# A change to a kernel

A Trainium2 kernel in raw Bass. Each change is traced through the code before it is run; then its result is given, and at the end why.

## The inputs

From the reference program:

~~~python
D_MODEL = 1024
BATCH = 1
SEQ = 256
DEPTH = 1
DEC_BATCH = 8
DEC_SEQ = 1
PAST_LEN = 2048
PAGE_SIZE = 128
D_MIX = D_MODEL
D_ATTN = D_MIX // 2
D_CONV = D_MIX - D_ATTN
HEAD_DIM = 64
N_HEADS = D_ATTN // HEAD_DIM
CONV_W = 3
MOBA_BLOCK = 256
MOBA_TOPK = 3
D_FF = 2816
FFN_CONV_W = 3
Q_CHUNK = 16
LN_EPS = 1e-5
DEEPNORM_ALPHA = (2.0 * DEPTH) ** 0.25
DEEPNORM_BETA = (8.0 * DEPTH) ** -0.25
D_IN_PROJ = 3 * D_ATTN + 3 * D_CONV
SPLITS = (D_ATTN, 2 * D_ATTN, 3 * D_ATTN, 3 * D_ATTN + D_CONV, 3 * D_ATTN + 2 * D_CONV)
kernel_name = "hymba_moba_shortconv_convffn_deepnorm_step"
_drawn_inputs = setup_inputs
def setup_inputs(seed: int = 0) -> dict:
    key = jax.random.key(seed)
    ks = jax.random.split(key, 20)
    n_pages = PAST_LEN // PAGE_SIZE
    n_phys = (DEC_BATCH * n_pages * 5) // 4
    f32 = jnp.float32
    x_prompt = jax.random.normal(ks[0], (BATCH, SEQ, D_MODEL), f32)
    x_sample = jax.random.normal(ks[1], (DEC_BATCH, DEC_SEQ, D_MODEL), f32)
    cache_k = jax.random.normal(ks[2], (DEPTH, n_phys, PAGE_SIZE, N_HEADS, HEAD_DIM), f32)
    cache_v = jax.random.normal(ks[3], (DEPTH, n_phys, PAGE_SIZE, N_HEADS, HEAD_DIM), f32) * DEEPNORM_BETA
    state_conv = jax.random.normal(ks[4], (DEPTH, DEC_BATCH, CONV_W - 1, D_CONV), f32)
    state_ffn_conv = jax.random.normal(ks[5], (DEPTH, DEC_BATCH, FFN_CONV_W - 1, 2 * D_FF), f32) * DEEPNORM_BETA
    page_table = jax.random.permutation(ks[6], n_phys)[:DEC_BATCH * n_pages].reshape(DEC_BATCH, n_pages).astype(jnp.int32)
    col_scale = jnp.concatenate([jnp.ones((2 * D_ATTN,), f32), jnp.full((D_ATTN,), DEEPNORM_BETA, f32),
                                 jnp.ones((3 * D_CONV,), f32)])
    w_in = jax.random.normal(ks[7], (DEPTH, D_MODEL, D_IN_PROJ), f32) * D_MODEL ** -0.5 * col_scale
    w_conv = jax.random.normal(ks[8], (DEPTH, CONV_W, D_CONV), f32) * CONV_W ** -0.5
    w_out = jax.random.normal(ks[9], (DEPTH, D_MIX, D_MODEL), f32) * D_MIX ** -0.5 * DEEPNORM_BETA
    ln1_g = 1.0 + 0.02 * jax.random.normal(ks[10], (DEPTH, D_MODEL), f32)
    ln1_b = 0.02 * jax.random.normal(ks[11], (DEPTH, D_MODEL), f32)
    w_ffn_up = jax.random.normal(ks[12], (DEPTH, D_MODEL, 2 * D_FF), f32) * D_MODEL ** -0.5 * DEEPNORM_BETA
    w_ffn_conv = jax.random.normal(ks[13], (DEPTH, FFN_CONV_W, 2 * D_FF), f32) * FFN_CONV_W ** -0.5
    w_ffn_down = jax.random.normal(ks[14], (DEPTH, D_FF, D_MODEL), f32) * D_FF ** -0.5 * DEEPNORM_BETA
    ln2_g = 1.0 + 0.02 * jax.random.normal(ks[15], (DEPTH, D_MODEL), f32)
    ln2_b = 0.02 * jax.random.normal(ks[16], (DEPTH, D_MODEL), f32)
    return {"x_prompt": x_prompt, "x_sample": x_sample, "cache_k": cache_k, "cache_v": cache_v,
            "state_conv": state_conv, "state_ffn_conv": state_ffn_conv, "page_table": page_table,
            "w_in": w_in, "w_conv": w_conv, "w_out": w_out, "ln1_g": ln1_g, "ln1_b": ln1_b,
            "w_ffn_up": w_ffn_up, "w_ffn_conv": w_ffn_conv, "w_ffn_down": w_ffn_down,
            "ln2_g": ln2_g, "ln2_b": ln2_b}
def setup_inputs(seed=0):
    import zlib
    import numpy as np
    out = dict(_drawn_inputs(seed))
    spreads = {}
    factors = {'ln1_g': 7.962, 'ln1_b': 7.743, 'ln2_g': 8.131, 'ln2_b': 8.153}
    for name, (base, spread) in spreads.items():
        noise = np.random.default_rng([zlib.crc32(name.encode()), seed]).standard_normal(out[name].shape)
        drawn = base * np.exp(spread * noise) if base else spread * noise
        out[name] = __import__('jax').numpy.asarray(drawn.astype(out[name].dtype))
    for name, factor in factors.items():
        out[name] = (out[name] * factor).astype(out[name].dtype)
    return out
~~~

## The kernel

This version passes the check below. Parts that the changes do not touch are left out, as marked.

~~~python
from contextlib import ExitStack
import numpy as np
import concourse.bass as bass
from concourse import mybir
ALU = mybir.AluOpType
ACT = mybir.ActivationFunctionType
AX = mybir.AxisListType
F32 = mybir.dt.float32
F32R = mybir.dt.float32r
I32 = mybir.dt.int32
P = 128
D = 1024
KT = D // P
NPR = 256
NS = 8
R = NPR + NS
NH, DH = 8, 64
DA = NH * DH
NPAGE, PAGE = 16, 128
NBLK = 8
TOPK = 3
PAST = NPAGE * PAGE
FF = 2816
FT = FF // P
ALPHA = 2.0 ** 0.25
EPS = 1e-5
ZW = 2 + NPR + 3 * NS
UW = ZW - 2
TAIL = NPR - 2
NTAIL = R - TAIL
GP = 4
SLOTS = NPAGE // GP
GD = GP - 1
FAR = 1.0e30
BIG = -1.0e30
STATE_ROWS = 2 * NS
STACK = STATE_ROWS + 3
def build(nc, x_prompt, x_sample, cache_k, cache_v, state_conv, state_ffn_conv, page_table,
# ... lines 39 to 50 left out
    with ctx:
        def sb(name, shape, dt=F32):
            return ctx.enter_context(nc.sbuf_tensor(name, shape, dt))[:]
        def sem(name):
            return ctx.enter_context(nc.semaphore(name))
# ... lines 56 to 64 left out
        rows = sb("rows", [P, 2, D])
        srows = sb("srows", [P, D])
        stT = sb("stT", [P, 48, STACK])
        lnr = sb("lnr", [16, P])
        lnT = sb("lnT", [P, 16])
        xsP = sb("xsP", [P, KT, 32])
        attention_mem = nc.sbuf_base - KT * 32 * 4
        T = sb("T", [P, NS, NPAGE + 1, NH])
# ... lines 73 to 76 left out
        OM = sb("OM", [P, 2, DA])
# ... lines 78 to 89 left out
        KV = sb("KV", [P, SLOTS * GP * DA])
# ... lines 91 to 118 left out
        w2 = [KV[:, s * FT * P:(s + 1) * FT * P] for s in range(2)]
        Z = KV[:, 2 * FT * P:2 * FT * P + 4 * ZW].rearrange("p (s n) -> p s n", s=4)
        U = KV[:, 2 * FT * P + 4 * ZW:2 * FT * P + 8 * ZW].rearrange("p (s n) -> p s n", s=4)
        uprows = sb("uprows", [2 * FT, NTAIL, P])
        def at(name, offset, shape):
            return nc.alloc_sbuf_tensor_at(name, shape, F32R, offset=offset)[:]
        unit = FT * P * 4
        whi = [at("whi0", wring_mem, [P, FT * P]), at("whi1", attention_mem, [P, FT * P])]
        wlo = [at("wlo0", wring_mem + unit, [P, FT * P]), at("wlo1", attention_mem + unit, [P, FT * P])]
        x1h = at("x1h", attention_mem + 2 * unit, [P, KT, R])
        assert attention_mem + 2 * unit + KT * R * 4 <= attention_end
        x1l = at("x1l", qk_mem + FT * R * 4, [P, KT, R])
        fh = at("fh", zbuf_mem, [P, FT, R])
        fl = at("fl", qk_mem, [P, FT, R])
        ftmp = sb("ftmp", [P, 2, R])
        rT = xT
        x1T = catT
# ... lines 136 to 139 left out
        ps = ctx.enter_context(nc.psum_tensor("ps", [P, 8, 512], F32))[:]
# ... lines 141 to 163 left out
        s_kused, s_vused = sem("k_slot_used"), sem("v_slot_used")
# ... lines 165 to 190 left out
        s_b1, s_x1 = sem("x1_ps"), sem("x1_ready")
        s_wu = [sem(f"w_up_landed{i}") for i in range(2)]
        s_hi, s_lo = sem("weights_high"), sem("weights_low")
        s_x1h, s_x1l = sem("x1_high"), sem("x1_low")
        s_fh, s_fs = sem("f_high"), sem("f_split")
        s_u, s_uz = sem("up_product"), sem("up_copied")
        s_zs = sem("up_states")
        s_c1 = sem("conv_steps")
        s_cv = sem("up_convolved")
        s_si = sem("silu_ready")
        s_f = sem("f_ready")
        s_utps, s_ut = sem("up_tail_ps"), sem("up_tail_rows")
        s_wd = [sem(f"w_down_landed{i}") for i in range(2)]
        s_dn, s_r2 = sem("down_product"), sem("residual2")
# ... lines 205 to 208 left out
        def states(t, n):
            return t[:, n, 0:STATE_ROWS].rearrange("p (b k) -> p b k", k=2)
        def tap(t, n, k):
            return t[:, n, STATE_ROWS + k:STATE_ROWS + k + 1]
        def new_cols(z):
            return z[:, NPR + 4:ZW:3]
        block = ctx.enter_context(nc.Block())
        @block.sync
        def _(sp):
# ... lines 218 to 222 left out
            def page_ids(b, first=0, n=NPAGE):
                return nc.values_load_multi_w_load_instructions(
                    pt[0:1, bass.ds(b * NPAGE + first, n)], engines=[mybir.EngineType.SP],
                    min_val=0, max_val=n_phys - 1)[1]
            def load(pages, ids, dst, landed):
                for g in range(GP):
                    sp.dma_start(dst[:, g, :], pages[bass.ds(ids[g], 1)].rearrange("o t d -> (o t) d")).then_inc(landed, 16)
# ... lines 230 to 248 left out
            with sp.Fori(1, NS) as b:
                ids = page_ids(b)
                for s in range(SLOTS):
                    sp.wait_ge(s_kused, b * SLOTS + (s + 1 - SLOTS))
                    load(pages_k, ids[GP * s:], kv[:, s], s_kv[s])
            ids = page_ids(0)
# ... lines 255 to 258 left out
            for s in range(SLOTS):
                sp.wait_ge(s_kused, (NS - 1) * SLOTS + s + 1)
                load(pages_v, ids[GP * s:], kv[:, s], s_kv[s])
            with sp.Fori(1, NS // 2) as i:
                for odd in range(2):
                    ids = page_ids(2 * i + odd)
                    for s in range(SLOTS):
                        sp.wait_ge(s_vused, 8 * i + (4 * odd + s + 1 - 8))
                        load(pages_v, ids[GP * s:], values_in[odd][:, s], (s_ve, s_kv)[odd][s])
            sp.wait_ge(s_rowcp, 6)
            kvr = rows.rearrange("p r (w d) -> p r w d", w=2)
            for w, (dst, dsts) in enumerate(((k_prompt, k_sample), (v_prompt, v_sample))):
                sp.dma_start(dst[0, 0].rearrange("(r p) h d -> p r (h d)", p=P), kvr[:, :, w, :]).then_inc(s_kvo, 16)
                sp.dma_start(dsts[0].rearrange("b t h d -> (b t) (h d)"),
                             srows[0:NS, w * DA:(w + 1) * DA]).then_inc(s_kvo, 16)
            sp.wait_ge(s_vused, NS * SLOTS)
            sp.dma_start(g2, ln2_g[0].partition_broadcast(P)).then_inc(s_g2, 16)
            sp.dma_start(b2, ln2_b[0].partition_broadcast(P)).then_inc(s_g2, 16)
# ... lines 277 to 279 left out
            def load_up(u, s):
                half = w2[s][:, 0:KT * 2 * P].rearrange("p (k a n) -> p k a n", k=KT, a=2)
                for a in range(2):
                    sp.dma_start(half[:, :, a, :], wup[:, :, bass.ds(u * P + a * FF, P)]).then_inc(s_wu[s], 16)
            sp.wait_ge(s_vused, NS * SLOTS)
            for s in range(2):
                load_up(s, s)
            with sp.Fori(1, FT // 2) as j:
                for s in range(2):
                    sp.wait_ge(s_lo, 2 * j + (s - 1))
                    load_up(2 * j + s, s)
            for s in range(2):
                sp.wait_ge(s_lo, FT - 1 + s)
                sp.dma_start(w2[s].rearrange("p (k n) -> p k n", k=FT), wdown[:, :, s * P:(s + 1) * P]).then_inc(s_wd[s], 16)
            with sp.Fori(1, KT // 2) as j:
                for s in range(2):
                    sp.wait_ge(s_lo, 2 * j + (FT + s - 1))
                    sp.dma_start(w2[s].rearrange("p (k n) -> p k n", k=FT),
                                 wdown[:, :, bass.ds(j * 2 * P + s * P, P)]).then_inc(s_wd[s], 16)
            sp.wait_ge(s_ut, 3)
            sp.dma_start(ffn_conv_prompt[0, 0].rearrange("r (n f) -> n r f", f=P), uprows[:, 0:2, :]).then_inc(s_out, 16)
            sp.dma_start(ffn_conv_sample[0, :, 1, :].rearrange("b (n f) -> n b f", f=P), uprows[:, 2:NTAIL, :]).then_inc(s_out, 16)
            yp = y_prompt[0].rearrange("(r p) d -> p r d", p=P)
            for r in range(2):
                sp.wait_ge(s_y, r + 1)
                sp.dma_start(yp[:, r, :], rows[:, r, :]).then_inc(s_out, 16)
            sp.wait_ge(s_y, 3)
            sp.dma_start(y_sample.rearrange("b t d -> (b t) d"), srows[0:NS, :]).then_inc(s_out, 16)
            sp.wait_ge(s_kvo, 16 * 4)
            sp.wait_ge(s_out, 16 * 9)
        @block.gpsimd
        def _(pool):
            steps = 0
            def chain(ins):
                nonlocal steps
                steps += 1
                ins.then_inc(s_pool, 1)
                pool.wait_ge(s_pool, steps)
            nc.gpsimd.memset(xsP, 0.0).then_inc(s_pad, 1)
            nc.gpsimd.memset(ones, 1.0).then_inc(s_ones, 1)
            nc.gpsimd.memset(nhalf, -0.5).then_inc(s_zero, 1)
            nc.gpsimd.memset(Pw, 0.0).then_inc(s_zero, 1)
            nc.gpsimd.memset(cz[:, 0:2], 0.0).then_inc(s_zero, 1)
            pool.wait_ge(s_zero, 3)
            pool.wait_ge(s_std, 2)
            for t in range(4):
                pool.wait_ge(s_ze, 20 + t + 1)
                nc.gpsimd.tensor_tensor(zT[:, 20 + t, :], zT[:, 16 + t, :], zT[:, 20 + t, :], ALU.mult).then_inc(s_ch, 1)
            pool.wait_ge(s_ch, 4)
            for t in range(4):
                chain(nc.gpsimd.tensor_copy(cz[:, 2:2 + NPR], zT[:, 20 + t, 0:NPR]))
# ... lines 331 to 338 left out
                nc.gpsimd.tensor_tensor(catT[:, 4 + t, NPR:R], cu[:, NPR + 2:UW:3], zT[:, 12 + t, NPR:R],
                                        ALU.mult).then_inc(s_cvT, 1)
            pool.wait_ge(s_rowcp, 6)
            kvr = rows.rearrange("p r (w d) -> p r w d", w=2)
            with pool.Fori(0, 4) as t:
                nc.gpsimd.tensor_copy(stage[:, 0, :], zT[:, bass.ds(t, 1), 0:NPR].rearrange("p o n -> p (o n)")).then_inc(s_stg, 1)
                nc.gpsimd.tensor_copy(stage[:, 1, :], zT[:, bass.ds(t + 4, 1), 0:NPR].rearrange("p o n -> p (o n)")).then_inc(s_stg, 1)
                nc.gpsimd.tensor_copy(vstage, kvr[:, :, 1, bass.ds(t * P, P)]).then_inc(s_stg, 1)
                pool.wait_ge(s_ho, 2 * t + 2)
            pool.wait_ge(s_vused, NS * SLOTS)
            nc.gpsimd.memset(Z[:, :, 0:2], 0.0).then_inc(s_zs, 1)
            def deviations(first):
                for r in range(3):
                    n = P if r < 2 else NS
                    pool.wait_ge(s_var, first + r + 1)
                    chain(nc.gpsimd.tensor_scalar(mv[0:n, r, 1:2], mv[0:n, r, 1:2], EPS, None, ALU.add))
                    nc.gpsimd.tensor_tensor(rstd[0:n, r:r + 1], mv[0:n, r, 1:2], nhalf[0:n, :], ALU.pow).then_inc(s_rstd, 1)
            deviations(0)
            with pool.Fori(0, FT // 2) as j:
                for q in range(4):
                    pool.wait_ge(s_cv, 4 * j + (q + 1))
                    src = stT[:, bass.ds(2 * j + (q // 2 + q % 2 * FT), 1), 0:STATE_ROWS].rearrange("p o (b k) -> p (o b) k", k=2)
                    dst = Z[:, q, 2 + NPR:ZW].rearrange("p (b k) -> p b k", k=3)[:, :, 0:2]
                    nc.gpsimd.tensor_copy(dst, src).then_inc(s_zs, 1)
                    if q % 2:
                        s = q // 2
                        pool.wait_ge(s_f, 2 * j + (s + 1))
                        ht = fh[:, bass.ds(2 * j + s, 1), :].rearrange("p o n -> p (o n)")
                        nc.gpsimd.tensor_copy(ht, ftmp[:, s, :]).then_inc(s_fh, 1)
                        pool.wait_ge(s_fh, 2 * j + (s + 1))
                        nc.gpsimd.tensor_tensor(fl[:, bass.ds(2 * j + s, 1), :].rearrange("p o n -> p (o n)"),
                                                ftmp[:, s, :], ht, ALU.subtract).then_inc(s_fs, 1)
            deviations(3)
        @block.scalar
        def _(act):
            def load_win(c):
                act.dma_start(wring[:, c % 2, :].rearrange("p (k n) -> p k n", k=KT),
                              win[:, :, c * 512:(c + 1) * 512]).then_inc(s_win[c % 2], 16)
            load_win(0)
            for b in range(NS):
                if b == 2:
                    load_win(1)
                act.wait_ge(s_qbps, b + 1)
                nc.scalar.activation(qb[:, b, :], ps[:, 4 + b % 2, :], ACT.Copy).then_inc(s_qb, 1)
            def sum_products(b, s):
                act.wait_ge(s_kused, SLOTS * b + (s + 1))
                for g in range(GD, GP):
                    for h in range(NH):
                        x = prod[:, s % 2, g * DA + h * DH:g * DA + (h + 1) * DH]
                        dst = T[:, bass.ds(b, 1), GP * s + g, h:h + 1].rearrange("p o h -> p (o h)")
                        ins = nc.scalar.activation(x, x, ACT.Copy, accum_out=dst)
                ins.then_inc(s_reda, 1)
            sum_products(0, 0)
            sum_products(0, 1)
            act.wait_ge(s_stps, 1)
            nc.scalar.activation(stT[:, 0:24, :].rearrange("p n r -> p (n r)"), ps[:, 0, 0:24 * STACK], ACT.Copy).then_inc(s_std, 1)
            act.wait_ge(s_stps, 2)
            nc.scalar.activation(stT[:, 24:48, :].rearrange("p n r -> p (n r)"), ps[:, 1, 0:24 * STACK], ACT.Copy).then_inc(s_std, 1)
            for k in range(KT):
                act.wait_ge(s_xps, k + 1)
                nc.scalar.activation(xT[:, k, :], ps[:, (2 + k) % 4, 0:R], ACT.Copy).then_inc(s_xc, 1)
            def z_tile(n):
                act.wait_ge(s_z, n + 1)
                nc.scalar.activation(zT[:, n, :], ps[:, n % 4, 0:R], ACT.Copy).then_inc(s_ze, 1)
# ... lines 403 to 418 left out
            for n in range(6):
# ... lines 420 to 422 left out
                else:
                    nc.scalar.activation(srows[0:NS, (n - 4) * DA:(n - 3) * DA], ps[0:NS, n % 4, :], ACT.Copy).then_inc(s_rowcp, 1)
            def exponentials(x):
                act.wait_ge(s_sh, x + 1)
                nc.scalar.activation(T[:, 4 * x:4 * x + 4], T[:, 4 * x:4 * x + 4], ACT.Exp, scale=0.125).then_inc(s_ex, 1)
            exponentials(0)
            for i in range(SLOTS):
# ... lines 430 to 439 left out
                    for r, (a, b) in enumerate(((0, P), (P, 3 * P))):
                        nc.scalar.activation(hs[:, s, a:b], hs[:, s, a:b], ACT.Exp, bias=hst[:, s, 1, r:r + 1], scale=0.125,
                                             accum_out=hst[:, s, 2, r:r + 1]).then_inc(s_he, 1)
                for s in range(2):
                    act.wait_ge(s_htp, 2 * i + s + 1)
                    nc.scalar.activation(hT[:, s, :], ps[:, 1 + s, 0:3 * P], ACT.Copy).then_inc(s_ht, 1)
                act.wait_ge(s_ho, 2 * i + 2)
                nc.scalar.activation(catT[:, bass.ds(i, 1), 0:NPR].rearrange("p o n -> p (o n)"),
                                     ps[:, 3, 0:NPR], ACT.Copy).then_inc(s_hoc, 1)
                act.wait_ge(s_ot, i + 2)
                nc.scalar.activation(catT[:, 0:4, bass.ds(2 * i + NPR, 2)],
                                     ps[:, 0, 0:8].rearrange("p (t s) -> p t s", s=2), ACT.Copy).then_inc(s_otc, 1)
            for m in range(KT):
                act.wait_ge(s_b1, m + 1)
                nc.scalar.activation(x1T[:, m, :], ps[:, m % 4, 0:R], ACT.Identity, bias=lnT[:, 8 + m:9 + m],
                                     scale=lnT[:, m:m + 1]).then_inc(s_x1, 1)
            act.sem_inc(s_uz, 4)
            def up_high(u, s):
                act.wait_ge(s_wu[s], 16 * (u - s) + 32)
                nc.scalar.activation(whi[s][:, 0:KT * 2 * P], w2[s][:, 0:KT * 2 * P], ACT.Copy).then_inc(s_hi, 1)
            def down_high(m, s):
                act.wait_ge(s_wd[s], 8 * (m - s) + 16)
                nc.scalar.activation(whi[s], w2[s], ACT.Copy).then_inc(s_hi, 1)
            def up_unit(u, s):
                for a in range(2):
                    q = 2 * s + a
                    act.wait_ge(s_cv, 2 * u + (a + 1))
                    act.wait_ge(s_u, 2 * u + (a + 1))
                    bank = ps[:, q, :]
                    nc.scalar.activation(Z[:, q, 2:2 + NPR], bank[:, 0:NPR], ACT.Copy)
                    nc.scalar.activation(new_cols(Z[:, q, :]), bank[:, NPR:R], ACT.Copy)
                    nc.scalar.activation(uptail[:, :, bass.ds(u + a * FT, 1)].rearrange("p n o -> p (n o)"),
                                         bank[:, TAIL:R], ACT.Copy).then_inc(s_uz, 1)
                act.wait_ge(s_cv, 2 * u + (2 + 4))
                nc.scalar.activation(U[:, 2 * s, 0:UW], U[:, 2 * s, 0:UW], ACT.Silu).then_inc(s_si, 1)
            up_high(0, 0)
            up_high(1, 1)
            with act.Fori(0, FT // 2 - 1) as j:
                for s in range(2):
                    act.wait_ge(s_u, 4 * j + (2 * s + 2))
                    up_high(2 * j + (s + 2), s)
                    up_unit(2 * j + s, s)
            for s in range(2):
                act.wait_ge(s_u, 2 * (FT - 2 + s) + 2)
                down_high(s, s)
                up_unit(FT - 2 + s, s)
            for c in range(3):
                act.wait_ge(s_utps, c + 1)
                n = min(4, NTAIL - 4 * c)
                nc.scalar.activation(uprows[:, 4 * c:4 * c + n, :].rearrange("p r f -> p (r f)"),
                                     ps[0:2 * FT, 4 + c, 0:n * P], ACT.Copy).then_inc(s_ut, 1)
            with act.Fori(1, KT // 2) as j:
                for s in range(2):
                    act.wait_ge(s_dn, 2 * j + (s - 1))
                    down_high(2 * j + s, s)
        @block.vector
        def _(dve):
            steps = 0
            def chain(ins):
                nonlocal steps
                steps += 1
                ins.then_inc(s_dve, 1)
                dve.wait_ge(s_dve, steps)
# ... lines 503 to 507 left out
            q4 = qb.rearrange("p b (o d) -> p b o d", o=1)
            def token_scores(first, end):
                with dve.Fori(first, end) as b:
                    dve.wait_ge(s_qb, b + 1)
                    q = q4[:, bass.ds(b, 1)].rearrange("p b o d -> p (b o) d").to_broadcast([P, GP, DA])
                    for s0 in (0, 2):
                        for s in (s0, s0 + 1):
                            dve.wait_ge(s_kv[s], 16 * GP * b + 16 * GP)
                            dve.wait_ge(s_red, SLOTS * b + (s + 1))
                            dve.wait_ge(s_reda, SLOTS * b + (s + 1))
                            nc.vector.tensor_tensor(prod[:, s % 2, :].rearrange("p (g d) -> p g d", g=GP), kv[:, s], q,
                                                    ALU.mult).then_inc(s_kused, 1)
                        for s in (s0, s0 + 1):
                            dve.wait_ge(s_kused, SLOTS * b + (s + 1))
                            dst = T[:, bass.ds(b, 1), GP * s:GP * s + GD, :].rearrange("p o g h -> p (o g h)")
                            nc.vector.tensor_reduce(dst, prod[:, s % 2, 0:GD * DA].rearrange("p (m d) -> p m d", d=DH),
                                                    AX.X, ALU.add)\
                                .then_inc(s_red, 1)
            def softmax(x):
# ... lines 527 to 555 left out
                chain(nc.vector.tensor_reduce(m32, ps[0:32, 5, 0:P], AX.X, ALU.max))
                nc.vector.tensor_scalar(dg32, ident[0:32, 0:32], m32[:, 0:1], None, ALU.mult).then_inc(s_dg, 1)
                dve.wait_ge(s_mps, x + 1)
                mb = ps[:, 5, P:P + 32].rearrange("p (b o h) -> p b o h", b=4, o=1).to_broadcast([P, 4, NPAGE + 1, NH])
                nc.vector.tensor_tensor(Th, Th, mb, ALU.subtract).then_inc(s_sh, 1)
                dve.wait_ge(s_ex, x + 1)
                ow = Th[:, :, NPAGE, :]
# ... lines 563 to 573 left out
            dve.wait_ge(s_lnps, 1)
            nc.vector.tensor_copy(lnT, ps[:, 6, 0:16]).then_inc(s_lnT, 1)
            dve.wait_ge(s_ze, 8)
            chain(nc.vector.tensor_tensor(qkT, zT[:, 0:4, NPR:R], zT[:, 4:8, NPR:R], ALU.mult))
# ... lines 578 to 580 left out
            token_scores(3, NS - 1)
            dve.wait_ge(s_red, 2 + (NS - 1) * SLOTS)
            dve.wait_ge(s_reda, 2 + (NS - 1) * SLOTS)
            softmax(0)
            token_scores(NS - 1, NS)
            dve.wait_ge(s_reda, 2 + NS * SLOTS)
            rd = rden.rearrange("p x (b o h) -> p (x b) o h", b=4, o=1)
            dve.wait_ge(s_zero, 3)
            dve.sem_inc(s_om, 2)
            def sample_weights(i):
                for s in range(2):
                    nc.vector.tensor_tensor(Pw[:, s, :, 0:NH], T[:, bass.ds(2 * i + s, 1)].rearrange("p o g h -> p (o g) h"),
                                            rd[:, bass.ds(2 * i + s, 1)].rearrange("p b o h -> p (b o) h")
                                            .to_broadcast([P, NPAGE + 1, NH]), ALU.mult).then_inc(s_pw, 1)
            def masked_values(i, s):
                dve.wait_ge(s_vused, 8 * i + (4 * s + 4))
                nc.vector.tensor_tensor(OM[:, s, :], ps[:, 6 + s, :], diag, ALU.mult).then_inc(s_om, 1)
            def head_probabilities(i):
# ... lines 599 to 607 left out
                for s in range(2):
                    dve.wait_ge(s_hm, 2 * i + (s + 1))
                    nc.vector.tensor_scalar(hst[:, s, 1, :], hst[:, s, 0, :], -0.125, None, ALU.mult).then_inc(s_nm, 1)
                for s in range(2):
                    dve.wait_ge(s_he, 4 * i + (2 * s + 2))
# ... lines 613 to 623 left out
            with dve.Fori(1, 4) as i:
# ... lines 625 to 627 left out
                dve.wait_ge(s_htp, 2 * i)
                head_probabilities(i)
                masked_values(i, 1)
            def normalise(n, x, out, r, first):
                for c in range(2):
                    last = nc.vector.bn_stats(stats[0:n, r, c, :], x[:, c * 512:(c + 1) * 512])
                chain(last)
                nc.vector.bn_aggr(mv[0:n, r, :], stats[0:n, r, :, :]).then_inc(s_var, 1)
                dve.wait_ge(s_rstd, first + r + 1)
                return nc.vector.tensor_scalar(out, x, mv[0:n, r, 0:1], rstd[0:n, r:r + 1], ALU.subtract, ALU.mult)
            row_tiles = ((P, ps[:, 4:6, :], rows[:, 0, :]), (P, ps[:, 6:8, :], rows[:, 1, :]),
                         (NS, ps[0:NS, 2:4, :], srows[0:NS, :]))
            for m in range(KT):
                dve.wait_ge(s_mix, m + 1)
                nc.vector.scalar_tensor_tensor(rT[:, m, :], xT[:, m, :], ALPHA, ps[:, m % 4, 0:R], ALU.mult, ALU.add)\
                    .then_inc(s_r1, 1)
            dve.wait_ge(s_kvo, 64)
            for r, (n, x, out) in enumerate(row_tiles):
                dve.wait_ge(s_n1, r + 1)
                normalise(n, x.rearrange("p c n -> p (c n)"), out, r, 0).then_inc(s_xh1, 1)
            for m in range(KT):
                dve.wait_ge(s_x1, m + 1)
                nc.vector.tensor_copy(x1h[:, m, :], x1T[:, m, :]).then_inc(s_x1h, 1)
                dve.wait_ge(s_x1h, m + 1)
                nc.vector.tensor_tensor(x1l[:, m, :], x1T[:, m, :], x1h[:, m, :], ALU.subtract).then_inc(s_x1l, 1)
            def low(v, s, n):
                dve.wait_ge(s_hi, v + 1)
                nc.vector.tensor_tensor(wlo[s][:, 0:n], w2[s][:, 0:n], whi[s][:, 0:n], ALU.subtract).then_inc(s_lo, 1)
            dve.sem_inc(s_cv, 4)
            def up_unit(u, s):
                for a in range(2):
                    dve.wait_ge(s_zs, 2 * u + (a + 2))
                    dve.wait_ge(s_uz, 2 * u + (a + 1 + 4))
                for k in (2, 1, 0):
                    for a in range(2):
                        q = 2 * s + a
                        w = stT[:, bass.ds(u + a * FT, 1), STATE_ROWS + k:STATE_ROWS + k + 1].rearrange("p o k -> p (o k)")
                        if k == 2:
                            ins = nc.vector.tensor_scalar(U[:, q, 0:UW], Z[:, q, 2:ZW], w, None, ALU.mult)
                        else:
                            dve.wait_ge(s_c1, 4 * u + (2 * (1 - k) + a + 1))
                            ins = nc.vector.scalar_tensor_tensor(U[:, q, 0:UW], Z[:, q, k:k + UW], w, U[:, q, 0:UW],
                                                                 ALU.mult, ALU.add)
                        ins.then_inc(s_c1 if k else s_cv, 1)
                dve.wait_ge(s_si, u + 1)
                dve.wait_ge(s_fs, u + 1)
                nc.vector.tensor_tensor(ftmp[:, s, 0:NPR], U[:, 2 * s, 0:NPR], U[:, 2 * s + 1, 0:NPR], ALU.mult)
                nc.vector.tensor_tensor(ftmp[:, s, NPR:R], U[:, 2 * s, NPR + 2:UW:3], U[:, 2 * s + 1, NPR + 2:UW:3],
                                        ALU.mult).then_inc(s_f, 1)
            dve.sem_inc(s_fs, 2)
            for s in range(2):
                low(s, s, KT * 2 * P)
            with dve.Fori(0, FT // 2 - 1) as j:
                for s in range(2):
                    low(2 * j + (s + 2), s, KT * 2 * P)
                    up_unit(2 * j + s, s)
            for s in range(2):
                low(FT + s, s, FT * P)
                up_unit(FT - 2 + s, s)
            dve.sem_inc(s_r2, 2)
            def second_residual(m, s):
                dve.wait_ge(s_dn, m + 1)
                nc.vector.scalar_tensor_tensor(rT[:, bass.ds(m, 1), :].rearrange("p o n -> p (o n)"),
                                               x1T[:, bass.ds(m, 1), :].rearrange("p o n -> p (o n)"),
                                               ALPHA, ps[:, s, 0:R], ALU.mult, ALU.add).then_inc(s_r2, 1)
            with dve.Fori(0, KT // 2 - 1) as j:
                for s in range(2):
                    low(2 * j + (FT + s + 2), s, FT * P)
                    second_residual(2 * j + s, s)
            for s in range(2):
                second_residual(KT - 2 + s, s)
# ... lines 699 to 705 left out
        def _(pe):
            def product(out, lhs, rhs, first=True, last=True):
                n = len(lhs)
                for k in range(n):
                    ins = nc.tensor.matmul(out, lhs[k], rhs[k], start=first and k == 0, stop=last and k == n - 1)
                return ins
            def turn(out, in_, n=P):
                return nc.tensor.transpose(out, in_, ident[0:n, 0:n])
            pe.wait_ge(s_id, 16)
# ... lines 715 to 727 left out
            for b in range(NS):
                if b >= 2:
                    pe.wait_ge(s_qb, b - 1)
                nc.tensor.matmul(ps[:, 4 + b % 2, :], sel[:, b:b + 1].to_broadcast([P, P]), qs,
                                 start=True, stop=True).then_inc(s_qbps, 1)
            pe.wait_ge(s_stack, 64)
            for n in range(48):
# ... lines 735 to 738 left out
            for k in range(KT):
# ... lines 740 to 743 left out
                for r in range(2):
                    turn(ps[:, (2 + k) % 4, r * P:(r + 1) * P], rows[:, r, k * P:(k + 1) * P])
                turn(ps[:, (2 + k) % 4, NPR:R], srows[0:NS, k * P:(k + 1) * P], NS).then_inc(s_xps, 1)
            pe.wait_ge(s_xc, KT)
            x_tiles = [xT[:, k, :] for k in range(KT)]
            def chunk(c):
                w = wring[:, c % 2, :].rearrange("p (k n) -> p k n", k=KT)
                pe.wait_ge(s_win[c % 2], 16 * (c // 2 + 1))
                for i in range(4):
                    n = 4 * c + i
                    if n >= 4:
                        pe.wait_ge(s_ze, n - 3)
                    product(ps[:, n % 4, 0:R], [w[:, k, i * P:(i + 1) * P] for k in range(KT)], x_tiles).then_inc(s_z, 1)
# ... lines 757 to 759 left out
            pe.wait_ge(s_xsP, 1)
            turn(ps[:, 6, 0:16], lnr, 16).then_inc(s_lnps, 1)
            for c in range(2, 5):
                chunk(c)
# ... lines 764 to 779 left out
            def gate_sums(x):
                pe.wait_ge(s_ownT, 4)
                pe.wait_ge(s_red, 16 * (x + 1) + 2)
                pe.wait_ge(s_reda, 16 * (x + 1) + 2)
                nc.tensor.matmul(ps[:, 4, :], ones, T[:, 4 * x:4 * x + 4, 0:NPAGE, :].rearrange("p b g h -> p b (g h)"),
                                 start=True, stop=True).then_inc(s_gps, 1)
            def softmax_sums(x):
                pe.wait_ge(s_pm, x + 1)
                turn(ps[0:32, 5, 0:P], smax).then_inc(s_pmps, 1)
                pe.wait_ge(s_dg, x + 1)
                nc.tensor.matmul(ps[:, 5, P:P + 32], ones[0:32, :], dg32, start=True, stop=True).then_inc(s_mps, 1)
                pe.wait_ge(s_sm, x + 1)
                nc.tensor.matmul(ps[:, 5, 160:192], ones, msum, start=True, stop=True).then_inc(s_dps, 1)
            gate_sums(0)
            softmax_sums(0)
# ... lines 795 to 803 left out
            def values(i, s):
                pe.wait_ge(s_pw, 2 * i + (s + 1))
                pe.wait_ge(s_om, 2 * i + (s + 1))
                for sl in range(SLOTS):
# ... lines 808 to 814 left out
                    if sl == SLOTS - 1:
                        ins = nc.tensor.matmul(ps[0:32, 6 + s, :], Pw[0:NS, s, NPAGE, :], srows[0:NS, DA:2 * DA],
                                               start=False, stop=True)
                    ins.then_inc(s_vused, 1)
            def head_scores(i):
                pe.wait_ge(s_stg, 3 * i + 3)
                for s in range(2):
                    h = slice(64 * s, 64 * s + 64)
                    nc.tensor.matmul(ps[:, 4 + s, 0:P], stage[h, 0, 0:P], stage[h, 1, 0:P], start=True, stop=True)
                    nc.tensor.matmul(ps[:, 4 + s, P:3 * P], stage[h, 0, P:NPR], stage[h, 1, :], start=True, stop=True)\
                        .then_inc(s_sc, 1)
            def outputs(i):
# ... lines 827 to 831 left out
                for s in range(2):
# ... lines 833 to 835 left out
                    nc.tensor.matmul(out, v[0], hT[:, s, 0:NPR], start=True, stop=False)
                    nc.tensor.matmul(out[:, P:NPR], v[1], hT[:, s, NPR:3 * P], start=False, stop=True).then_inc(s_ho, 1)
                pe.wait_ge(s_otc, i + 1)
                for s in range(2):
# ... lines 840 to 865 left out
            def to_rows(done):
                for bank, c0, n in ((4, 0, P), (6, P, P), (2, NPR, NS)):
                    for m in range(KT):
                        ins = turn(ps[0:n, bank + m // 4, m % 4 * P:(m % 4 + 1) * P], rT[:, m, c0:c0 + n])
                    ins.then_inc(done, 1)
            pe.wait_ge(s_r1, KT)
            to_rows(s_n1)
            for r in range(3):
                pe.wait_ge(s_xh1, r + 1)
            for m in range(KT):
                if m >= 4:
                    pe.wait_ge(s_x1, m - 3)
                for r in range(2):
                    turn(ps[:, m % 4, r * P:(r + 1) * P], rows[:, r, m * P:(m + 1) * P])
                turn(ps[:, m % 4, NPR:R], srows[0:NS, m * P:(m + 1) * P], NS).then_inc(s_b1, 1)
            def split_product(out, wh, wl, xh, xl):
                n = len(wh)
                for k in range(n):
                    nc.tensor.matmul(out, wh[k], xh[k], start=k == 0, stop=False)
                    nc.tensor.matmul(out, wh[k], xl[k], start=False, stop=False)
                    ins = nc.tensor.matmul(out, wl[k], xh[k], start=False, stop=k == n - 1)
                return ins
            pe.wait_ge(s_x1l, KT)
            with pe.Fori(0, FT // 2) as j:
                for s in range(2):
                    wh, wl = (w[s][:, 0:KT * 2 * P].rearrange("p (k a n) -> p k a n", k=KT, a=2) for w in (whi, wlo))
                    pe.wait_ge(s_lo, 2 * j + (s + 1))
                    for a in range(2):
                        pe.wait_ge(s_uz, 4 * j + (2 * s + a + 1))
                        split_product(ps[:, 2 * s + a, 0:R], [wh[:, k, a, :] for k in range(KT)],
                                      [wl[:, k, a, :] for k in range(KT)], [x1h[:, k, :] for k in range(KT)],
                                      [x1l[:, k, :] for k in range(KT)]).then_inc(s_u, 1)
            pe.wait_ge(s_uz, 4 + 2 * FT)
            for r in range(NTAIL):
                ins = turn(ps[0:2 * FT, 4 + r // 4, r % 4 * P:(r % 4 + 1) * P], uptail[:, r, :])
                if r % 4 == 3 or r == NTAIL - 1:
                    ins.then_inc(s_utps, 1)
            pe.wait_ge(s_fs, FT + 2)
            with pe.Fori(0, KT // 2) as j:
                for s in range(2):
                    wh, wl = (w[s].rearrange("p (k n) -> p k n", k=FT) for w in (whi, wlo))
                    pe.wait_ge(s_lo, 2 * j + (FT + s + 1))
                    pe.wait_ge(s_r2, 2 * j + (s + 1))
                    split_product(ps[:, s, 0:R], [wh[:, k, :] for k in range(FT)], [wl[:, k, :] for k in range(FT)],
                                  [fh[:, k, :] for k in range(FT)], [fl[:, k, :] for k in range(FT)]).then_inc(s_dn, 1)
            pe.wait_ge(s_r2, 2 + KT)
            pe.wait_ge(s_ut, 3)
            to_rows(s_n2)
def constants():
    h = np.arange(1, NH + 1, dtype=np.float64)
    sl = (-8.0 * 2.0 ** (-8.0 * h / NH)).astype(np.float32)
    tok = np.arange(P)
    past = PAST - (np.arange(NPAGE)[None, :] * PAGE + tok[:, None])
    k = np.arange(P)
    d00 = tok[:, None] - k[None, :]
    own = np.where(d00 >= 0, d00, FAR)
    diag = np.zeros((P, NH, DH), np.float32)
# ... lines 923 to 938 left out
_INS = ["x_prompt", "x_sample", "cache_k", "cache_v", "state_conv", "state_ffn_conv", "page_table",
        "w_in", "w_conv", "w_out", "ln1_g", "ln1_b", "w_ffn_up", "w_ffn_conv", "w_ffn_down", "ln2_g", "ln2_b"]
_OUTS = [(1, NPR, D), (NS, 1, D), (1, 1, NPR, NH, DH), (1, 1, NPR, NH, DH), (1, 1, 2, DA), (1, 1, 2, 2 * FF),
         (1, NS, 1, NH, DH), (1, NS, 1, NH, DH), (1, NS, 2, DA), (1, NS, 2, 2 * FF)]
def kernel(**inputs):
# ... lines 944 to 949 left out
    for name, a in given.items():
        arrays[f"in_{name}"] = a
        args.append(nc.dram_tensor(f"in_{name}", a.shape, mybir.dt.from_np(a.dtype), kind="ExternalInput").ap())
    for i, shape in enumerate(_OUTS):
        args.append(nc.dram_tensor(f"out_{i}", shape, F32, kind="ExternalOutput").ap())
# ... lines 955 to 958 left out
~~~

## The check

Each version is built for the chip and then run in the instruction-level simulator with its race detector on. The run must end, and the outputs must be finite and agree with the reference within bounds. A version can fail by a data race, a semaphore race, a deadlock, NaN or inf, wrong values, a read of memory that it has not written, or a refusal by the build. The simulator fills memory that was never written with NaN and refuses most reads of bytes that still belong to an earlier tile.

## Change 1, to the kernel above

~~~diff
--- before.py
+++ after.py
@@ -354,20 +354,27 @@
                     chain(nc.gpsimd.tensor_scalar(mv[0:n, r, 1:2], mv[0:n, r, 1:2], EPS, None, ALU.add))
                     nc.gpsimd.tensor_tensor(rstd[0:n, r:r + 1], mv[0:n, r, 1:2], nhalf[0:n, :], ALU.pow).then_inc(s_rstd, 1)
             deviations(0)
-            with pool.Fori(0, FT // 2) as j:
-                for q in range(4):
-                    pool.wait_ge(s_cv, 4 * j + (q + 1))
-                    src = stT[:, bass.ds(2 * j + (q // 2 + q % 2 * FT), 1), 0:STATE_ROWS].rearrange("p o (b k) -> p (o b) k", k=2)
-                    dst = Z[:, q, 2 + NPR:ZW].rearrange("p (b k) -> p b k", k=3)[:, :, 0:2]
+            def unit_states(u, s):
+                for a in range(2):
+                    pool.wait_ge(s_cv, 2 * u + (a + 1))
+                    src = stT[:, bass.ds(u + a * FT, 1), 0:STATE_ROWS].rearrange("p o (b k) -> p (o b) k", k=2)
+                    dst = Z[:, 2 * s + a, 2 + NPR:ZW].rearrange("p (b k) -> p b k", k=3)[:, :, 0:2]
                     nc.gpsimd.tensor_copy(dst, src).then_inc(s_zs, 1)
-                    if q % 2:
-                        s = q // 2
-                        pool.wait_ge(s_f, 2 * j + (s + 1))
-                        ht = fh[:, bass.ds(2 * j + s, 1), :].rearrange("p o n -> p (o n)")
-                        nc.gpsimd.tensor_copy(ht, ftmp[:, s, :]).then_inc(s_fh, 1)
-                        pool.wait_ge(s_fh, 2 * j + (s + 1))
-                        nc.gpsimd.tensor_tensor(fl[:, bass.ds(2 * j + s, 1), :].rearrange("p o n -> p (o n)"),
-                                                ftmp[:, s, :], ht, ALU.subtract).then_inc(s_fs, 1)
+            def split_f(u, s):
+                pool.wait_ge(s_f, u + 1)
+                ht = fh[:, bass.ds(u, 1), :].rearrange("p o n -> p (o n)")
+                nc.gpsimd.tensor_copy(ht, ftmp[:, s, :]).then_inc(s_fh, 1)
+                pool.wait_ge(s_fh, u + 1)
+                nc.gpsimd.tensor_tensor(fl[:, bass.ds(u, 1), :].rearrange("p o n -> p (o n)"),
+                                        ftmp[:, s, :], ht, ALU.subtract).then_inc(s_fs, 1)
+            for s in range(2):
+                unit_states(s, s)
+            with pool.Fori(0, FT // 2 - 1) as j:
+                for s in range(2):
+                    split_f(2 * j + s, s)
+                    unit_states(2 * j + (s + 2), s)
+            for s in range(2):
+                split_f(FT - 2 + s, s)
             deviations(3)
         @block.scalar
         def _(act):
@@ -449,17 +456,20 @@
                 act.wait_ge(s_ot, i + 2)
                 nc.scalar.activation(catT[:, 0:4, bass.ds(2 * i + NPR, 2)],
                                      ps[:, 0, 0:8].rearrange("p (t s) -> p t s", s=2), ACT.Copy).then_inc(s_otc, 1)
-            for m in range(KT):
-                act.wait_ge(s_b1, m + 1)
-                nc.scalar.activation(x1T[:, m, :], ps[:, m % 4, 0:R], ACT.Identity, bias=lnT[:, 8 + m:9 + m],
-                                     scale=lnT[:, m:m + 1]).then_inc(s_x1, 1)
-            act.sem_inc(s_uz, 4)
             def up_high(u, s):
                 act.wait_ge(s_wu[s], 16 * (u - s) + 32)
                 nc.scalar.activation(whi[s][:, 0:KT * 2 * P], w2[s][:, 0:KT * 2 * P], ACT.Copy).then_inc(s_hi, 1)
             def down_high(m, s):
                 act.wait_ge(s_wd[s], 8 * (m - s) + 16)
                 nc.scalar.activation(whi[s], w2[s], ACT.Copy).then_inc(s_hi, 1)
+            act.wait_ge(s_vused, NS * SLOTS)
+            up_high(0, 0)
+            up_high(1, 1)
+            for m in range(KT):
+                act.wait_ge(s_b1, m + 1)
+                nc.scalar.activation(x1T[:, m, :], ps[:, m % 4, 0:R], ACT.Identity, bias=lnT[:, 8 + m:9 + m],
+                                     scale=lnT[:, m:m + 1]).then_inc(s_x1, 1)
+            act.sem_inc(s_uz, 4)
             def up_unit(u, s):
                 for a in range(2):
                     q = 2 * s + a
@@ -470,19 +480,24 @@
                     nc.scalar.activation(new_cols(Z[:, q, :]), bank[:, NPR:R], ACT.Copy)
                     nc.scalar.activation(uptail[:, :, bass.ds(u + a * FT, 1)].rearrange("p n o -> p (n o)"),
                                          bank[:, TAIL:R], ACT.Copy).then_inc(s_uz, 1)
+            def silu(u, s):
                 act.wait_ge(s_cv, 2 * u + (2 + 4))
                 nc.scalar.activation(U[:, 2 * s, 0:UW], U[:, 2 * s, 0:UW], ACT.Silu).then_inc(s_si, 1)
-            up_high(0, 0)
-            up_high(1, 1)
-            with act.Fori(0, FT // 2 - 1) as j:
-                for s in range(2):
-                    act.wait_ge(s_u, 4 * j + (2 * s + 2))
-                    up_high(2 * j + (s + 2), s)
-                    up_unit(2 * j + s, s)
-            for s in range(2):
-                act.wait_ge(s_u, 2 * (FT - 2 + s) + 2)
-                down_high(s, s)
-                up_unit(FT - 2 + s, s)
+            def period(u, s, high, *unit):
+                act.wait_ge(s_u, 2 * u + 2)
+                high(*unit, s)
+                silu(u - 1, 1 - s)
+                up_unit(u, s)
+            act.wait_ge(s_u, 2)
+            up_high(2, 0)
+            up_unit(0, 0)
+            with act.Fori(0, FT // 2 - 2) as j:
+                period(2 * j + 1, 1, up_high, 2 * j + 3)
+                period(2 * j + 2, 0, up_high, 2 * j + 4)
+            period(FT - 3, 1, up_high, FT - 1)
+            period(FT - 2, 0, down_high, 0)
+            period(FT - 1, 1, down_high, 1)
+            silu(FT - 1, 1)
             for c in range(3):
                 act.wait_ge(s_utps, c + 1)
                 n = min(4, NTAIL - 4 * c)
@@ -637,7 +652,12 @@
                 return nc.vector.tensor_scalar(out, x, mv[0:n, r, 0:1], rstd[0:n, r:r + 1], ALU.subtract, ALU.mult)
             row_tiles = ((P, ps[:, 4:6, :], rows[:, 0, :]), (P, ps[:, 6:8, :], rows[:, 1, :]),
                          (NS, ps[0:NS, 2:4, :], srows[0:NS, :]))
+            def low(v, s, n):
+                dve.wait_ge(s_hi, v + 1)
+                nc.vector.tensor_tensor(wlo[s][:, 0:n], w2[s][:, 0:n], whi[s][:, 0:n], ALU.subtract).then_inc(s_lo, 1)
             for m in range(KT):
+                if m >= 4 and m < 6:
+                    low(m - 4, m - 4, KT * 2 * P)
                 dve.wait_ge(s_mix, m + 1)
                 nc.vector.scalar_tensor_tensor(rT[:, m, :], xT[:, m, :], ALPHA, ps[:, m % 4, 0:R], ALU.mult, ALU.add)\
                     .then_inc(s_r1, 1)
@@ -650,9 +670,6 @@
                 nc.vector.tensor_copy(x1h[:, m, :], x1T[:, m, :]).then_inc(s_x1h, 1)
                 dve.wait_ge(s_x1h, m + 1)
                 nc.vector.tensor_tensor(x1l[:, m, :], x1T[:, m, :], x1h[:, m, :], ALU.subtract).then_inc(s_x1l, 1)
-            def low(v, s, n):
-                dve.wait_ge(s_hi, v + 1)
-                nc.vector.tensor_tensor(wlo[s][:, 0:n], w2[s][:, 0:n], whi[s][:, 0:n], ALU.subtract).then_inc(s_lo, 1)
             dve.sem_inc(s_cv, 4)
             def up_unit(u, s):
                 for a in range(2):
@@ -669,21 +686,28 @@
                             ins = nc.vector.scalar_tensor_tensor(U[:, q, 0:UW], Z[:, q, k:k + UW], w, U[:, q, 0:UW],
                                                                  ALU.mult, ALU.add)
                         ins.then_inc(s_c1 if k else s_cv, 1)
+            def gated(u, s):
                 dve.wait_ge(s_si, u + 1)
                 dve.wait_ge(s_fs, u + 1)
                 nc.vector.tensor_tensor(ftmp[:, s, 0:NPR], U[:, 2 * s, 0:NPR], U[:, 2 * s + 1, 0:NPR], ALU.mult)
                 nc.vector.tensor_tensor(ftmp[:, s, NPR:R], U[:, 2 * s, NPR + 2:UW:3], U[:, 2 * s + 1, NPR + 2:UW:3],
                                         ALU.mult).then_inc(s_f, 1)
             dve.sem_inc(s_fs, 2)
-            for s in range(2):
-                low(s, s, KT * 2 * P)
-            with dve.Fori(0, FT // 2 - 1) as j:
-                for s in range(2):
-                    low(2 * j + (s + 2), s, KT * 2 * P)
-                    up_unit(2 * j + s, s)
-            for s in range(2):
-                low(FT + s, s, FT * P)
-                up_unit(FT - 2 + s, s)
+            def period(u, s, v, n):
+                low(v, s, n)
+                gated(u - 1, 1 - s)
+                up_unit(u, s)
+            low(2, 0, KT * 2 * P)
+            up_unit(0, 0)
+            with dve.Fori(0, FT // 2 - 2) as j:
+                period(2 * j + 1, 1, 2 * j + 3, KT * 2 * P)
+                period(2 * j + 2, 0, 2 * j + 4, KT * 2 * P)
+            period(FT - 3, 1, FT - 1, KT * 2 * P)
+            period(FT - 2, 0, FT, FT * P)
+            gated(FT - 2, 0)
+            up_unit(FT - 1, 1)
+            gated(FT - 1, 1)
+            low(FT + 1, 1, FT * P)
             dve.sem_inc(s_r2, 2)
             def second_residual(m, s):
                 dve.wait_ge(s_dn, m + 1)
@@ -878,36 +902,45 @@
                 for r in range(2):
                     turn(ps[:, m % 4, r * P:(r + 1) * P], rows[:, r, m * P:(m + 1) * P])
                 turn(ps[:, m % 4, NPR:R], srows[0:NS, m * P:(m + 1) * P], NS).then_inc(s_b1, 1)
-            def split_product(out, wh, wl, xh, xl):
+            def split_product(out, wh, wl, xh, xl, ready=None, credits=0):
                 n = len(wh)
                 for k in range(n):
+                    if ready is not None:
+                        pe.wait_ge(ready, k + 1 + credits)
                     nc.tensor.matmul(out, wh[k], xh[k], start=k == 0, stop=False)
                     nc.tensor.matmul(out, wh[k], xl[k], start=False, stop=False)
                     ins = nc.tensor.matmul(out, wl[k], xh[k], start=False, stop=k == n - 1)
                 return ins
-            pe.wait_ge(s_x1l, KT)
-            with pe.Fori(0, FT // 2) as j:
-                for s in range(2):
-                    wh, wl = (w[s][:, 0:KT * 2 * P].rearrange("p (k a n) -> p k a n", k=KT, a=2) for w in (whi, wlo))
-                    pe.wait_ge(s_lo, 2 * j + (s + 1))
-                    for a in range(2):
-                        pe.wait_ge(s_uz, 4 * j + (2 * s + a + 1))
-                        split_product(ps[:, 2 * s + a, 0:R], [wh[:, k, a, :] for k in range(KT)],
-                                      [wl[:, k, a, :] for k in range(KT)], [x1h[:, k, :] for k in range(KT)],
-                                      [x1l[:, k, :] for k in range(KT)]).then_inc(s_u, 1)
+            def up_tiles(u, s, first=False):
+                wh, wl = (w[s][:, 0:KT * 2 * P].rearrange("p (k a n) -> p k a n", k=KT, a=2) for w in (whi, wlo))
+                pe.wait_ge(s_lo, u + 1)
+                for a in range(2):
+                    pe.wait_ge(s_uz, 2 * u + (a + 1))
+                    split_product(ps[:, 2 * s + a, 0:R], [wh[:, k, a, :] for k in range(KT)],
+                                  [wl[:, k, a, :] for k in range(KT)], [x1h[:, k, :] for k in range(KT)],
+                                  [x1l[:, k, :] for k in range(KT)], s_x1l if first and a == 0 else None).then_inc(s_u, 1)
+            up_tiles(0, 0, first=True)
+            up_tiles(1, 1)
+            with pe.Fori(1, FT // 2) as j:
+                for s in range(2):
+                    up_tiles(2 * j + s, s)
+            def down_tile(m, s, ready=None, credits=0):
+                wh, wl = (w[s].rearrange("p (k n) -> p k n", k=FT) for w in (whi, wlo))
+                pe.wait_ge(s_lo, m + (FT + 1))
+                pe.wait_ge(s_r2, m + 1)
+                split_product(ps[:, s, 0:R], [wh[:, k, :] for k in range(FT)], [wl[:, k, :] for k in range(FT)],
+                              [fh[:, k, :] for k in range(FT)], [fl[:, k, :] for k in range(FT)], ready, credits)\
+                    .then_inc(s_dn, 1)
             pe.wait_ge(s_uz, 4 + 2 * FT)
+            down_tile(0, 0, s_fs, 2)
             for r in range(NTAIL):
                 ins = turn(ps[0:2 * FT, 4 + r // 4, r % 4 * P:(r % 4 + 1) * P], uptail[:, r, :])
                 if r % 4 == 3 or r == NTAIL - 1:
                     ins.then_inc(s_utps, 1)
-            pe.wait_ge(s_fs, FT + 2)
-            with pe.Fori(0, KT // 2) as j:
-                for s in range(2):
-                    wh, wl = (w[s].rearrange("p (k n) -> p k n", k=FT) for w in (whi, wlo))
-                    pe.wait_ge(s_lo, 2 * j + (FT + s + 1))
-                    pe.wait_ge(s_r2, 2 * j + (s + 1))
-                    split_product(ps[:, s, 0:R], [wh[:, k, :] for k in range(FT)], [wl[:, k, :] for k in range(FT)],
-                                  [fh[:, k, :] for k in range(FT)], [fl[:, k, :] for k in range(FT)]).then_inc(s_dn, 1)
+            down_tile(1, 1)
+            with pe.Fori(1, KT // 2) as j:
+                for s in range(2):
+                    down_tile(2 * j + s, s)
             pe.wait_ge(s_r2, 2 + KT)
             pe.wait_ge(s_ut, 3)
             to_rows(s_n2)
~~~

### Trace

1. The hunks, in order.
- Pool: the loop becomes `unit_states` (stT, Z; s_cv, s_zs) and `split_f` (ftmp, fh, fl; s_f, s_fh, s_fs), with states two units ahead.
- ACT: `up_high(0,0)` and `up_high(1,1)` (whi0, whi1) move ahead of the x1T loop, behind a new s_vused wait. `sem_inc(s_uz, 4)` stays after the loop.
- ACT: `silu` is split out and runs one unit late inside `period`.
- DVE: `low(0)` and `low(1)` (wlo0, wlo1) move into the residual loop at m = 4, 5.
- DVE: `gated` is split out and delayed. `low(FT+1)` goes last.
- PE: `pe.wait_ge(s_x1l, KT)` and `pe.wait_ge(s_fs, FT + 2)` are removed and replaced by per-k waits. `down_tile(0)` moves before the tail transposes (banks 4 to 6).

2. Early `up_high` and `low`. Each writes 2048 × 4 = 8192 bytes: whi0 at wring_mem, whi1 at attention_mem (over xsP, T and later tensors), wlo one unit of 11264 bytes higher. Are the old readers finished? ACT has waited s_vused ≥ 32, s_ho ≥ 8 and `s_ot` before these copies. T's reader `sample_weights` reaches s_vused through s_pw. What else occupies wring and the attention region at this point is in left-out lines and is not judged. The w2 source is covered by s_wu[s] ≥ 32, and SP issues those loads after s_vused ≥ 32. `low(0)` waits s_hi ≥ 1 and `low(1)` s_hi ≥ 2, matching the two copies. The operands are the same as before, all in SBUF.

3. Pool counts. s_cv starts with 4 credits, so unit u's convolution brings it to 2u+5 and 2u+6. `unit_states(u)` waits 2u+a+1, which is unit u−2's last read of Z slot 2s+a.
- u = 0, 1 wait 1 to 4, the credits.
- u = 10 waits 21, 22, from unit 8.
- u = 21 waits 43, 44, from unit 19.
The loop j = 0..9 gives states 2..21 and splits 0..19; the tail gives splits 20, 21. s_zs reaches 2u+a+2 after the memset's 1, the value DVE waits for. The counts agree.

4. ACT counts. The prologue does `up_high(2)` after s_u ≥ 2. The loop j = 0..8 covers u = 1..18 with highs 3..20. Then come period 19 (high 21), period 20 (`down_high(0)`), period 21 (`down_high(1)`) and `silu(21)`. s_hi therefore counts v+1 in order up to 24. Each overwrite of whi[s] follows `act.wait_ge(s_u, 2 * u + 2)`, TensorE's last read of it. `silu(u−1)` waits s_cv ≥ 2u+4, unit u−1's second convolution, and uses slot 1−s, the right parity.

5. DVE counts. `low(v)` runs in order 0, 1, 2, 3..20, 21, 22, 23. The overwrite of wlo[s] is ordered after TensorE's reads through s_u and then s_hi. `gated(u)` waits s_si ≥ u+1 and s_fs ≥ u+1; with 2 credits the latter is split u−2, the last reader of ftmp[s]. Can `up_unit(u)` overwrite U before `gated(u−2)` has read it? `gated(u−2)` raises s_f, `split_f(u−2)` waits on it and precedes `unit_states(u)` on Pool, and `up_unit(u)` waits for that s_zs. For u = 21 the chain passes through split 19. The reuse is ordered.

6. Cycles. In period u, `low(u+2)` needs high(u+2). That needs s_u ≥ 2u+2 and the load gated on s_lo ≥ u+1, both fed by `low(u)` two periods earlier. TensorE unit u needs s_uz ≥ 2u+a+1, which is unit u−2's copy. In the tail, `gated(20)` needs `silu(20)`, which sits behind `down_high(1)`; that needs s_lo ≥ 22, given by `low(21)` in period 19. `down_tile(0)` needs s_lo ≥ 23 and s_r2 ≥ 1. The s_r2 credit follows `low(23)`, which needs only s_hi ≥ 24. Every wait is met by earlier work.

7. Removed wait `s_fs ≥ FT + 2`. In `down_tile(0)` step k waits s_fs ≥ k+3, which is split k; fh[k] is covered by Pool's own s_fh wait. At k = 21 the value is 24 = FT+2, so later tiles inherit the full wait. Banks 0 and 1 were last read by ACT's `up_unit`, covered by `pe.wait_ge(s_uz, 4 + 2 * FT)`. The tail transposes use banks 4 to 6, and ACT reads them behind s_utps, apart from banks 0 and 1.

8. Removed wait `s_x1l ≥ KT`, data side. Step k waits s_x1l ≥ k+1. x1l[k] raises it, and x1h[k] precedes it through `dve.wait_ge(s_x1h, m + 1)`. The a = 1 product and `up_tiles(1,1)` come after k = 7, where the wait is 8. The SBUF operands are safe.

9. The same removed wait, PSUM side. ACT's loop reads `ps[:, m % 4, 0:R]`, so bank 0 is read at m = 0 and at m = 4. `up_tiles(0, 0, first=True)` with a = 0 writes `ps[:, 0, 0:R]` with `start=True` at k = 0. Is ACT's m = 4 read complete before that write? TensorE's waits up to that matmul are these:
- `pe.wait_ge(s_x1, m - 3)`: largest value 4 at m = 7, covering ACT reads m = 0..3 only.
- s_lo ≥ 1: `low(0)`, now issued in the residual loop, long before any x1T copy.
- s_x1l ≥ 1: covers s_x1 ≥ 1, that is m = 0.
- s_uz ≥ 1: met by `act.sem_inc(s_uz, 4)`.

The last is a standalone increment, attached to no activation, and ACT never waits on s_x1 before it. The Trainium skill, "PSUM — Partial Sum Buffer", states that a sequencer-side semaphore operation waits only for earlier instructions to be dispatched, and that only an increment on the producing instruction signals completion. ACT's own latest wait, s_b1 ≥ 8, carries only TensorE's knowledge, s_x1 ≥ 4. In the old code s_x1l ≥ 8 implied s_x1 ≥ 8 and so ordered all eight bank reads. Now the read that raises s_x1 to 5 is not waited for until k = 4, after twelve matmuls have been issued onto the same columns of bank 0. TensorE's write and ScalarE's read of the same bytes have no ordering edge. Banks 1, 2, 3 (m = 5, 6, 7) are written only after s_x1l ≥ 8 and are safe.

10. Weighing. The pipeline counts in steps 3 to 7 close, and no cycle appears. The missing edge in step 9 lies in the printed lines and is absent on every schedule, since it depends on the wait values and not on timing. In a typical schedule the m = 4 copy may finish first, so values could stay right, but a detector that follows ordering should report it. A possible earlier fault at the whi0, whi1 and wlo overwrites depends on left-out lines and would be of the same kind. The forecast is a data race on PSUM bank 0 between the first up-projection matmul and ACT's x1T copy at m = 4.

Verdict before the run: it fails with a data race (chance of passing: 17 in 100).

### Result

The version failed with a data race.

~~~text
PsumBankConflict: PSUM bank conflict (core 0): PE WRITE(ps) and the earlier Activation READ(ps) both use PSUM bank 0, partitions 0-31, and nothing orders them: the earlier instruction is Activation instruction #357 and engine PE is only synchronized with Activation instructions through #356.
Prior Instruction I-2325 : ACT Activation wait:S[x1_ps]>=5 out=[dt.float32@catT_set+1056:[[2112, 128], [1, 264]]] in=[dt.float32@ps_set:[[4096, 128], [1, 264]], dt.float32@lnT_set+12:[[16, 128], [1, 1]], dt.float32@lnT_set+4:[[16, 128], [1, 1]], 0] func=ActivationFunctionType.Identity  update:S[x1_ready]++1
Current Instruction I-4052 :  PE Matmult wait:S[x1_low]>=1 out=[dt.float32@ps_set:[[4096, 128], [1, 264]]] in=[dt.float32r@x1h_53_set:[[2112, 128], [1, 264]], dt.float32r@whi0_49_set:[[2816, 128], [1, 128]]] start_tensor_calc=True stop_tensor_calc=False tile_size=(128, 128) tile_position=(0, 0) 
~~~

## Trying a fix

Step 9 found this fault. I-2325, Activation #357, is the x1T copy that waits `x1_ps` >= 5 and raises `x1_ready` to 5; I-4052 is the k = 0 matmul on bank 0, and PE knows Activation only through #356. TensorE must see s_x1 ≥ 5 before that matmul.

~~~diff
--- before.py
+++ after.py
@@ -920,4 +920,5 @@
                                   [wl[:, k, a, :] for k in range(KT)], [x1h[:, k, :] for k in range(KT)],
                                   [x1l[:, k, :] for k in range(KT)], s_x1l if first and a == 0 else None).then_inc(s_u, 1)
+            pe.wait_ge(s_x1, KT - 3)
             up_tiles(0, 0, first=True)
             up_tiles(1, 1)
~~~

KT − 3 is 5, raised by the m = 4 copy itself, so its read of bank 0 is complete before the first matmul. Banks 1 to 3 still follow s_x1l ≥ 8. The copy needs only s_b1 ≥ 5, already issued, so no cycle arises. Steps 3 to 8 hold on a recount; the remaining risk is a fault later in the reordered pipeline that the first message hid, including memory reuse in left-out lines. Chance of passing: 90 in 100.

The patched version passed the check.

The run confirms the added edge: the conflict on bank 0 is gone and no second fault shows in the simulator; the patched version was not run on a chip. The patch cures the fault. It gives up the overlap of the k = 0 to 3 products with the m = 4 copy and keeps the rest of the change. Reading the x1T transposes from banks 4 to 7, in both loops, would be another place to mend.

## Why change 1 failed

The rule is from the Trainium skill, "PSUM — Partial Sum Buffer": two engines on one bank and quadrant need a semaphore between them, and an increment signals completion when it sits on the producing instruction or on a drain. Before the change `pe.wait_ge(s_x1l, KT)` implied s_x1 ≥ 8 and so gave that edge. On a chip (not run), an overlap would raise a collision error and could corrupt x1T tile 4.

The trace in hindsight. Step 9 decided the case and named the pair of instructions. It states the rule too narrowly, since an increment on a drain also signals completion; no drain stands before this credit. Its twelve matmuls (4 × 3) recount correctly, as do the counts in steps 3 to 8.

Step 2 rested on left-out lines: what else occupies wring and the attention region, and the loop bound behind s_ho ≥ 8. The patched version keeps the early `up_high` and `low` writes and the pipelined loops and passes, so the check finds no second fault there. That settles the doubt of step 10 for the simulator only.

To carry over. When one wait for a full count is replaced by per-step waits so that a matmul starts earlier, list everything the full count implied, including other engines' reads of the PSUM bank the matmul writes. A standalone semaphore credit does not stand in for the completion of those reads unless it sits on a drain, a drain of its engine stands between those reads and the credit, or its engine has first waited for their completion.
